# A change to a kernel

A Trainium2 kernel in raw Bass. Each change is traced through the code before it is run; then its result is given, and at the end why.

## The inputs

From the reference program:

~~~python
D_MODEL = 1024
BATCH = 1
SEQ = 512
DEPTH = 1
CHUNK = 64
HEAD_DIM = 64
D_RWKV = 512
D_ATT = 512
D_MIX = D_RWKV + D_ATT
N_RWKV_HEADS = D_RWKV // HEAD_DIM
N_ATT_HEADS = D_ATT // HEAD_DIM
LORA_W = 64
LORA_A = 64
N_LEFT_CHUNKS = 8
BAND = (N_LEFT_CHUNKS + 1) * CHUNK
REL_CLIP = 128
N_REL = CHUNK + REL_CLIP
RMS_EPS = 1e-6
GN_EPS = 64e-5
D_SHIFT = 4 * D_RWKV + LORA_W + LORA_A
D_IN = D_SHIFT + 4 * D_ATT
D_MIX_2 = D_MODEL
SSD_WIDTH = D_MIX_2 // 2
SSD_HEAD_DIM = 64
SSD_HEADS = SSD_WIDTH // SSD_HEAD_DIM
SSD_GROUPS = 2
SSD_STATE = 128
SSD_CONV = 4
SSD_CHUNK = 128
ATTN_WIDTH = D_MIX_2 // 4
ATTN_HEAD_DIM = 64
ATTN_HEADS = ATTN_WIDTH // ATTN_HEAD_DIM
ATTN_BLOCK = 128
CONV_WIDTH = D_MIX_2 - SSD_WIDTH - ATTN_WIDTH
CONV_KERNEL = 31
XBC_WIDTH = SSD_WIDTH + 2 * SSD_GROUPS * SSD_STATE
D_IN_2 = SSD_WIDTH + XBC_WIDTH + SSD_HEADS + 3 * ATTN_WIDTH + ATTN_HEADS + 2 * CONV_WIDTH
N_EXPERT_GROUPS = 4
EXPERTS_PER_GROUP = 8
TOP_K = 2
D_EXPERT = 512
def setup_inputs(seed=0):
    out = dict(first_inputs(seed))
    for name, value in second_inputs(seed + 1).items():
        if name != "x":
            out[name + "_2"] = value
    return out
def setup_inputs(seed=0):
    import zlib
    import numpy as np
    out = dict(_drawn_inputs(seed))
    spreads = {}
    factors = {'b_ada': 3.905,
     'w2': 4.417,
     'k_k': 8.0,
     'k_a': 5.31,
     'lnx_g': 4.336,
     'lnx_b': 8.0,
     'q_norm_g': 8.0,
     'k_norm_g': 8.0,
     'rel_bias': 5.151,
     'norm_mix_g_2': 6.496,
     'ssd_conv_b_2': 7.637,
     'ssd_d_2': 200.0,
     'ssd_norm_g_2': 7.919,
     'fox_f_bias_2': 3.531,
     'fox_norm_g_2': 8.0,
     'cm_conv_b_2': 8.0,
     'cm_ln_g_2': 8.0,
     'cm_ln_b_2': 8.0,
     'norm_ffn_g_2': 5.35,
     'b_router_group_2': 8.0,
     'b_router_expert_2': 8.0,
     'final_norm_g_2': 22.637}
    for name, (base, spread) in spreads.items():
        noise = np.random.default_rng([zlib.crc32(name.encode()), seed]).standard_normal(out[name].shape)
        drawn = base * np.exp(spread * noise) if base else spread * noise
        out[name] = jnp.asarray(drawn.astype(out[name].dtype))
    for name, factor in factors.items():
        out[name] = (out[name] * factor).astype(out[name].dtype)
    return out
~~~

## The kernel

This version passes the check below. Parts that the changes do not touch are left out, as marked.

~~~python
import concourse.bass as bass
from concourse import mybir
from contextlib import ExitStack
P = 128
SEQ, DM = 512, 1024
TT = SEQ // P
KD = DM // P
HD = 64
PAIRS = 4
D_RWKV = 512
N_REL = 192
REL_CLIP, REL_BACK = 128, 63
# ... lines 13 to 30 left out
def pack_columns(inputs):
    import numpy as np
    out = np.zeros((P, NCOLS), np.float32)
    for name, w in COLS:
        at = COL_AT[name]
        if name == "dtf_bias":
            out[0:8, at] = np.asarray(inputs["ssd_dt_bias_2"]).reshape(8)
            out[8:12, at] = np.asarray(inputs["fox_f_bias_2"]).reshape(4)
            continue
# ... lines 40 to 60 left out
def build_program(nc, A):
    fp32, i32, u32 = mybir.dt.float32, mybir.dt.int32, mybir.dt.uint32
    ALU, ACT, AX = mybir.AluOpType, mybir.ActivationFunctionType, mybir.AxisListType
    MUL, ADD, SUB, MAX, MIN = ALU.mult, ALU.add, ALU.subtract, ALU.max, ALU.min
    V, S, G, T = nc.vector, nc.scalar, nc.gpsimd, nc.tensor
    ctx = ExitStack()
    with ctx:
# ... lines 68 to 75 left out
        ident = sb("ident", [P, P])
        masks = sb("masks", [P, 4 * P])
        ones, head_ones = masks[:, 0:P], masks[:, P:2 * P]
# ... lines 79 to 84 left out
            def take(self, *shape):
                n = 1
                for d in shape:
                    n *= d
                assert self.at + n <= 36864, (self.at, n)
                a = arena[:, self.at:self.at + n]
                self.at += n
                if len(shape) == 2:
                    a = a.rearrange("p (a b) -> p a b", b=shape[1])
                elif len(shape) == 3:
                    a = a.rearrange("p (a b c) -> p a b c", b=shape[1], c=shape[2])
                return a
# ... lines 97 to 145 left out
        for p in range(PAIRS):
            q = p + 1 if p + 1 < PAIRS else None
            for c in range(TT):
                plan(("tok", p, c), "act")
# ... lines 150 to 179 left out
            plan(("akv", p), "act")
            if not q:
                plan(("va", 2), "act")
            plan(("TaT", p), "act")
# ... lines 184 to 306 left out
            def done(self, ins):
                self.n += 1
                ins.then_inc(self.sem, 1)
                self.eng.wait_ge(self.sem, self.n)
# ... lines 311 to 323 left out
        def full(ins):
            ins.then_inc(filled, 1)
            pe_next[0] += 1
        def take(eng, name):
            eng.wait_ge(filled, fill_at[name] + 1)
            return banks[bank_of[fill_at[name]]]
        def empty(eng, by, ins, name):
            assert given[by][name] == empty_next[by][0], name
            empty_next[by][0] += 1
            ins.then_inc(emptied[by], 1)
            eng.wait_ge(emptied[by], given[by][name])
# ... lines 335 to 353 left out
        alr = [phase.take(TT, 2, P) for _ in range(2)]
        er = phase.take(SEQ + P)
        tok = phase.take(TT, 4, P)
# ... lines 357 to 362 left out
        DmT = phase.take(8, P)
        ident_half = phase.take(HD)
        akv = phase.take(TT, 2, HD)
        TaT = phase.take(TT, P)
        Ut = phase.take(TT, P)
        Sb = phase.take(3, P)
# ... lines 369 to 377 left out
        fcol = [tiny(4) for _ in range(2)]
# ... lines 379 to 477 left out
        CH = lambda c: slice(c * P, (c + 1) * P)
# ... lines 479 to 517 left out
        def pool_block1(eng):
# ... lines 519 to 529 left out
            done(G.memset(ident[:, :], 0.0))
            done(G.memset(head_ones, 0.0))
# ... lines 532 to 539 left out
            done(G.memset(DmT[64:128, :, 0:HD], 0.0))
            done(G.memset(scan_mask.rearrange("p (c t) -> p c t", t=P)[:, :, 0:1], 0.0))
            done(G.memset(head_ones[0:64, 0:64], 1.0))
            done(G.memset(head_ones[64:128, 64:128], 1.0))
            done(G.affine_select(out=ident[:, :], in_=ident[:, :], compare_op=ALU.not_equal, fill=1.0,
# ... lines 545 to 563 left out
            done(G.tensor_copy(ident_half[0:64], ident[0:64, 0:HD]))
            done(G.tensor_copy(ident_half[64:128], ident[64:128, HD:P]))
# ... lines 566 to 651 left out
        def pe_hT_tile(i, t):
            T.wait_ge(s_xn, NORM0 + TT * (i - 1) + t + 1)
            for half in range(2):
                bank = fill(("hT", i, t, half))
                for j in range(4):
                    last = T.transpose(bank[:, CH(j)], xn_tiles[i - 1][t][:, 4 * half + j::KD], ident[:, :])
# ... lines 658 to 664 left out
        def pe_out(i, before_tile, first_tile=None, after_tile=None):
            for t in range(TT):
                before_tile(t)
                if not t and first_tile is not None:
                    first_tile()
                    continue
# ... lines 671 to 690 left out
        def pe_norm(i, ks):
            T.wait_ge(s_xn, i + 1)
            for k in ks:
                bank = fill(("hT", i, k))
                for t in range(TT):
                    last = T.transpose(bank[:, CH(t)], xn[:, t, k::KD], ident[:, :])
# ... lines 697 to 728 left out
        BK = lambda m: slice(m * HD, (m + 1) * HD)
        def gram_low(p):
# ... lines 731 to 733 left out
            for c in range(TT):
                for q in range(2):
                    for h in range(2):
                        r = slice(64 * h, 64 * h + 64)
                        last = T.matmul(two[h][64 * q:64 * q + 64, BK(c)], alr[p % 2][r, c, 0, BK(q)],
# ... lines 739 to 741 left out
        def gram_up(p, j, i, src):
            two = [fill(("gram", p, h, j), h) for h in range(2)]
            for u in range(2):
                c = 2 * i + u
                for h in range(2):
                    r = slice(64 * h, 64 * h + 64)
                    last = T.matmul(two[h][:, 256 * u:256 * u + 256], src[r, CH(c)],
                                    alr[p % 2][r, c, :, :].rearrange("p a t -> p (a t)"), start=True, stop=True)
                    if u:
                        full(last)
        def blocks(name, stat, mov, halves):
            bank = fill(name)
            for m in range(8):
                for q in halves:
                    r = slice(64 * q, 64 * q + 64)
                    last = T.matmul(bank[r, BK(m)], stat[r, m, :], mov[r, m, :], start=True, stop=True)
            full(last)
        def pe_block1(eng):
# ... lines 760 to 763 left out
            def key_norm(p):
                eng.wait_ge(s_sq, SQUARE["key", p])
                full(T.matmul(fill(("kk", p))[:, :], head_ones, t_rn, start=True, stop=True))
            def bonus(p):
                eng.wait_ge(s_bk, p + 1)
                full(T.matmul(fill(("bonus", p))[:, :], head_ones, t_bonus[p % 2], start=True, stop=True))
            def mean(p):
                wait_emptied(eng, ("Y", p))
                full(T.matmul(fill(("mean", p))[:, :], head_ones, t_y, start=True, stop=True))
            def variance(p):
                eng.wait_ge(s_sq, SQUARE["out", p])
                full(T.matmul(fill(("var", p))[:, :], head_ones, t_yn, start=True, stop=True))
# ... lines 776 to 782 left out
            for k in range(KD):
                for h in range(2):
                    last = T.matmul(banks[ADA_BANK][64 * h:64 * h + 64, 2 * k:2 * k + 2], mod_row[:, k::KD], ident[:, 32 * h::64], start=True, stop=True)
# ... lines 786 to 802 left out
            for p in range(PAIRS):
# ... lines 804 to 816 left out
                def ada_step():
                    if q:
                        pe_ada(2 + p, ada_k[0])
                        ada_k[0] += 1
                eng.wait_ge(s_ops, 3 * p + 1)
                for c in range(TT):
                    bank = fill(("tok", p, c))
                    for i, src in enumerate((alr[p % 2][:, c, 0, :], t_b[:, CH(c)], t_k2[:, CH(c)], sh[:, 2, CH(c)])):
                        last = T.transpose(bank[:, CH(i)], src, ident[:, :])
                    full(last)
                gram_low(p)
                gram_up(p, 1, 0, t_b)
                gram_up(p, 2, 1, t_b)
                if p:
                    mean(p - 1)
                if not q:
                    eng.wait_ge(s_mod, 5)
                ada_step()
                va_rows(1)
                for l in range(1, LEVELS - 1):
                    eng.wait_ge(s_lf, (LEVELS - 2) * p + l)
                    if l == 1:
                        eng.wait_ge(s_ops, 3 * p + 2)
                    else:
                        wait_emptied(eng, ("D", p, l - 1))
                    blocks(("W", p, l), Lfc[l % 2], Dc, (0, 1))
                    if l <= 4 and q:
                        pe_proj(("proj", q, PROJ_ORDER[l - 1]))
                    elif q and l == LEVELS - 2:
                        ada_step()
                    else:
                        va_rows(2 if l <= 4 else 1)
                    wait_emptied(eng, ("W", p, l))
                    if l > 1:
                        wait_emptied(eng, ("DT", p, l - 1))
                    else:
                        eng.wait_ge(s_ops, 3 * p + 3)
                    blocks(("D", p, l), Tc, Wc, (0, 1) if l < LEVELS - 2 else (0,))
                    blocks(("DT", p, l), Wc, Tc, (0, 1))
                    if l == 1:
                        gram_up(p, 3, 0, t_k2)
                        gram_up(p, 4, 1, t_k2)
                        if p:
                            variance(p - 1)
                        if q:
                            lora(q)
                    if l == 2 and q:
                        key_norm(q)
                    if l == LEVELS - 2 and q:
                        bonus(q)
                wait_emptied(eng, ("D", p, LEVELS - 2))
                bank = fill(("W", p, LEVELS - 1))
                for m in range(8):
                    last = T.matmul(bank[64:128, BK(m)], LbT[0:64, m, 0, HD:P], Dc[0:64, m, :], start=True, stop=True)
                full(last)
                ada_step()
                va_rows(1)
                wait_emptied(eng, ("W", p, LEVELS - 1))
                wait_emptied(eng, ("DT", p, LEVELS - 2))
                bank = fill(("DT", p, LEVELS - 1))
                for m in range(8):
                    last = T.matmul(bank[0:64, BK(m)], Wc[64:128, m, :], DmT[64:128, m, HD:P], start=True, stop=True)
                full(last)
                bank = fill(("akv", p))
                for c in range(TT):
                    for h in range(2):
                        last = T.matmul(bank[:, (2 * c + h) * HD:(2 * c + h + 1) * HD], LkT[:, 4 * h + c, 0, :],
                                        tok[:, c, 3, h * HD:(h + 1) * HD], start=True, stop=True)
                full(last)
                va_rows(1)
                wait_emptied(eng, ("DT", p, LEVELS - 1))
                bank = fill(("TaT", p))
                for c in range(TT):
                    for h in range(2):
                        last = T.matmul(bank[64 * h:64 * h + 64, CH(c)], tok[:, c, 0, h * HD:(h + 1) * HD],
                                        DmT[:, 4 * h + c, :], start=True, stop=True)
                full(last)
                ada_step()
                wait_emptied(eng, ("TaT", p))
                def out_chunk(c, bank):
# ... lines 897 to 904 stand in the diff
                for c in range(TT):
# ... lines 906 to 926 stand in the diff
                full(out_chunk(TT - 1, fill(("Y", p))))
                va_rows(1)
                assert ada_k[0] == (KD if q else 0)
                assert va_quarter[0] == (0 if q else TT * TT)
            mean(PAIRS - 1)
            pe_proj(("aproj", 0, 0))
            variance(PAIRS - 1)
            pe_proj(("aproj", 0, 1))
            def qk_sums(p):
                for j, n in enumerate(("qn", "kn")):
                    eng.wait_ge(s_asq, 2 * p + j + 1)
                    full(T.matmul(fill((n, p))[:, :], head_ones, asq[:, j, :], start=True, stop=True))
            def scores(p, t):
                n = (t + 1) * P
                if not t:
                    eng.wait_ge(s_qk, p + 1)
                two = [fill(("score", p, t, h), h) for h in range(2)]
                for h in range(2):
                    r = slice(64 * h, 64 * h + 64)
                    full(T.matmul(two[h][:, 0:n], qns[r, p % 2, CH(t)], kns[r, p % 2, 0:n], start=True, stop=True))
            def turn_probs(i, p, t):
                for h in range(2):
                    eng.wait_ge(s_prob, 2 * i + h + 1)
                    bank = fill(("PT", p, t, h))
                    for j in range(t + 1):
                        last = T.transpose(bank[:, CH(j)], sc[:, 2 * (i % 2) + h, CH(j)], ident[:, :])
                    full(last)
            def out_rows(i, p, t):
                for h in range(2):
                    wait_emptied(eng, ("PT", p, t, h))
                bank = fill(("O", p, t))
                for j in range(t + 1):
                    for h in range(2):
                        last = T.matmul(bank[64 * h:64 * h + 64, 0:P], va[:, j, (2 * p + h) * HD:(2 * p + h + 1) * HD],
                                        PTs[:, 2 * (i % 2) + h, CH(j)], start=j == 0, stop=j == t)
                full(last)
            def proj_part(name, bank, ks):
                w = chunk_ready(name)
                for k in ks:
                    last = T.matmul(bank[:, :], w[:, k, :], hT[:, k, :], start=k == 0, stop=k == KD - 1)
                if KD - 1 in ks:
                    full(last)
            def beside_scores(p, t):
                if p + 1 < PAIRS:
                    if t == 2:
                        qk_sums(p + 1)
                        proj_part(("aproj", p + 1, 2), begin(("aproj", p + 1, 2)), range(0, 4))
                    elif t < 2:
                        pe_proj(("aproj", p + 1, t))
                    else:
                        proj_part(("aproj", p + 1, 2), fill(("aproj", p + 1, 2)), range(4, KD))
                elif t < 2:
                    if not t:
                        eng.wait_ge(s_wo, 64)
                        eng.wait_ge(s_pair, PAIRS)
                        for u in range(TT):
                            wait_emptied(eng, ("O", PAIRS - 2, u)) if u < TT - 1 else None
                    pe_out_part(0, 0, t, begin(("out", 0, 0, t)), FIRST_K, True, False)
                elif t == 2:
                    wait_emptied(eng, ("O", PAIRS - 2, TT - 1))
                    wait_emptied(eng, ("O", PAIRS - 1, 0))
                    for half in range(2):
                        pe_out_part(0, 0, half, begin(("out", 0, 0, half)), LAST_K, False, True)
                else:
                    wait_emptied(eng, ("O", PAIRS - 1, 1))
                    pe_out_part(0, 1, 0, fill(("out", 0, 1, 0)), range(KD), True, True)
            FIRST_K, LAST_K = range(KD - 1), (KD - 1,)
            bank = begin(("aproj", 0, 2))
            proj_part(("aproj", 0, 2), bank, range(0, 4))
            qk_sums(0)
            proj_part(("aproj", 0, 2), fill(("aproj", 0, 2)), range(4, KD))
            scores(0, 0)
            for i, (p, t) in enumerate(STEPS_A):
                if i + 1 < len(STEPS_A):
                    scores(*STEPS_A[i + 1])
                beside_scores(p, t)
                turn_probs(i, p, t)
                if i:
                    out_rows(i - 1, *STEPS_A[i - 1])
            out_rows(len(STEPS_A) - 1, *STEPS_A[-1])
# ... lines 1007 to 1029 left out
        def act_block1(eng):
# ... lines 1031 to 1072 left out
            def decay_exp(p):
                eng.wait_ge(s_dec, p + 1)
                S.activation(t_exc, t_exc, ACT.Exp)
                S.activation(fcol[p % 2][:, 0:3], fcol[p % 2][:, 0:3], ACT.Exp)
# ... lines 1077 to 1096 left out
            for p in range(PAIRS):
                q = p + 1 if p + 1 < PAIRS else None
                for c in range(TT):
                    bank = take(S, ("tok", p, c))
                    empty(S, "act", S.activation(tok[:, c, :, :], b3(bank[:, :]), ACT.Copy), ("tok", p, c))
# ... lines 1102 to 1104 left out
                r = slice(0, 64)
# ... lines 1106 to 1114 left out
                for l in range(1, LEVELS):
                    r = slice(0 if l < LEVELS - 1 else 64, 128)
# ... lines 1117 to 1136 left out
                bank = take(S, ("akv", p))
                empty(S, "act", S.activation(akv.rearrange("p c h i -> p (c h i)"), bank[:, :], ACT.Copy), ("akv", p))
                if not q:
                    va_out(2)
                bank = take(S, ("TaT", p))
                empty(S, "act", S.activation(TaT.rearrange("p c t -> p (c t)"), bank[:, :], ACT.Copy), ("TaT", p))
                for c in range(TT):
                    bank = take(S, ("U", p, c))
                    empty(S, "act", S.activation(Ut[:, c, :], bank[:, 0:P], ACT.Copy), ("U", p, c))
# ... lines 1146 to 1251 left out
        def dve_block1(eng):
# ... lines 1253 to 1286 left out
            def decays(p):
# ... lines 1288 to 1293 left out
                dve.done(V.tensor_tensor(fcol[p % 2][:, 0:3], cum3[:, 0:3, P - 1], midf[:, 1:4], ADD))
# ... lines 1295 to 1300 left out
            def operands(p):
                a = alr[p % 2]
# ... lines 1303 to 1334 left out
            proj_shift(0, 0)
            proj_shift(0, 1)
            decay_clamp(0)
            proj_shift(0, 2)
            decays(0)
            key_norm_in(0)
            bonus_in(0)
            proj_shift(0, 3)
            operands(0)
            dve_ada(1)
            bonus_out(0)
            eye8 = ident_half.rearrange("p (o t) -> p o t", o=1).to_broadcast([P, 8, HD])
            tri2 = tri.rearrange("p (o a) t -> p o (a t)", o=1).to_broadcast([P, 2, 2 * P])
            def gram_masked(p, j, dst, i):
                for h in range(2):
                    bank = take(V, ("gram", p, h, j))
                    m = 4 * h + 2 * i
                    empty(V, "dve", V.tensor_tensor(dst[:, m:m + 2, :, :].rearrange("p m a t -> p m (a t)"),
                                                    b3(bank[:, :], 256), tri2, MUL), ("gram", p, h, j))
            def level_add(p, l):
                for n, dst in (("D", Dc), ("DT", Tc)):
                    bank = take(V, (n, p, l))
                    empty(V, "dve", V.tensor_tensor(dst, b3(bank[:, :], HD), dst, ADD), (n, p, l))
            for p in range(PAIRS):
                q = p + 1 if p + 1 < PAIRS else None
                for h in range(2):
                    bank = take(V, ("gram", p, h, 0))
                    empty(V, "dve", V.tensor_tensor(Dc[:, 4 * h:4 * h + 4, :], b3(bank[:, 0:256], HD),
                                                    level_lo[:, 0:HD].rearrange("p (o t) -> p o t", o=1).to_broadcast([P, TT, HD]), MUL),
                          ("gram", p, h, 0))
                dve.done(V.tensor_tensor(Dc, Dc, eye8, ADD))
                eng.sem_inc(s_ops, 1)
                if p:
                    eng.wait_ge(s_lf, (LEVELS - 2) * p)
                r = slice(64, 128)
                for i in range(2):
                    for h in range(2):
                        two = b3(take(V, ("gram", p, h, 1 + i))[:, :], 256)
                        m = 4 * h + 2 * i
                        last = V.tensor_copy(LTc[r, m:m + 2, :], two[r, :, r])
                dve.done(last)
                eng.sem_inc(s_lt, 1)
                eng.wait_ge(s_lt, 2 * p + 2)
                dve.done(V.tensor_tensor(Tc, LTc, level_up[:, 0:1, 0:HD].to_broadcast([P, 8, HD]), MUL))
                dve.done(V.tensor_tensor(Tc, Tc, eye8, ADD))
                eng.sem_inc(s_ops, 1)
                gram_masked(p, 1, LbT, 0)
                gram_masked(p, 2, LbT, 1)
                if p:
                    center(p - 1)
                level_add(p, 1)
                gram_masked(p, 3, LkT, 0)
                gram_masked(p, 4, LkT, 1)
                if q:
                    proj_shift(q, 0)
                if p:
                    pair_out(p - 1)
                if q:
                    decay_clamp(q)
                level_add(p, 2)
                if q:
                    key_norm_in(q)
                    proj_shift(q, 1)
                    decays(q)
                    bonus_in(q)
                level_add(p, 3)
                if q:
                    proj_shift(q, 2)
                    operands(q)
                level_add(p, 4)
                if q:
                    proj_shift(q, 3)
                l = LEVELS - 2
                bank = take(V, ("D", p, l))
                empty(V, "dve", V.tensor_tensor(Dc[0:64], b3(bank[0:64, :], HD), Dc[0:64], ADD), ("D", p, l))
                bank = take(V, ("DT", p, l))
                V.tensor_tensor(DmT[0:64, :, 0:HD], b3(bank[0:64, :], HD), Tc[0:64], ADD)
                empty(V, "dve", V.tensor_tensor(DmT[64:128, :, HD:P], b3(bank[64:128, :], HD), Tc[64:128], ADD), ("DT", p, l))
                if q:
                    bonus_out(q)
# ... lines 1415 to 1423 stand in the diff
                    dve_ada(2 + p)
            center(PAIRS - 1)
            pair_out(PAIRS - 1)
            eng.wait_ge(s_const, C_BIAS)
            def qk_normed(p):
                eng.wait_ge(s_arn, 2 * p + 2)
                V.scalar_tensor_tensor(qns[:, p % 2, :], aq[:, 0, :], qneg8, asq[:, 0, :], MUL, MUL)
                dve.done(V.scalar_tensor_tensor(kns[:, p % 2, :], aq[:, 1, :], col("k_norm_g"), asq[:, 1, :], MUL, MUL))
                eng.sem_inc(s_qk, 1)
            def gate_clamped(p):
                eng.wait_ge(s_aeg, p + 1)
                dve_clamp(("agate", p), aegs[:, p % 2, :])
            def gate_made(p):
                dve_sigmoid(("agate", p))
                dve.done(V.tensor_tensor(aegs[:, p % 2, :], aegs[:, p % 2, :], aq[:, 2, :], MUL))
                eng.sem_inc(s_aegate, 1)
            def scores(i, p, t):
                n = (t + 1) * P
                for h in range(2):
                    u = 2 * (i % 2) + h
                    name = ("score", p, t, h)
                    bank = take(V, name)
                    empty(V, "dve", V.tensor_tensor_reduce(
                        out=sc[:, u, 0:n], in0=bank[:, 0:n], in1=bias[:, 2 * p + h, 512 - n:512], scale=1.0,
                        scalar=3.0e38, op0=ADD, op1=MIN, accum_out=nmx[:, u:u + 1]), name)
                    eng.sem_inc(s_smax, 1)
            def probs(i, t):
                n = (t + 1) * P
                both = slice(2 * (i % 2), 2 * (i % 2) + 2)
                eng.wait_ge(s_pexp, 2 * i + 2)
                dve.done(V.reciprocal(rrec[:, both], rsum[:, both]))
                for h in range(2):
                    u = 2 * (i % 2) + h
                    dve.done(V.tensor_scalar(sc[:, u, 0:n], sc[:, u, 0:n], rrec[:, u:u + 1], None, MUL))
                    eng.sem_inc(s_prob, 1)
            def out_rows(p, t):
                name = ("O", p, t)
                bank = take(V, name)
                empty(V, "dve", V.tensor_tensor(yT[:, 4 + p, CH(t)], bank[:, 0:P], aegs[:, p % 2, CH(t)], MUL), name)
            qk_normed(0)
            scores(0, 0, 0)
            gate_clamped(0)
            for i, (p, t) in enumerate(STEPS_A):
                if i + 1 < len(STEPS_A):
                    scores(i + 1, *STEPS_A[i + 1])
                probs(i, t)
                if not t:
                    gate_made(p)
                if p + 1 < PAIRS:
                    if t == 2:
                        qk_normed(p + 1)
                    if t == 3:
                        gate_clamped(p + 1)
                elif not t:
                    eng.wait_ge(s_modld, 16 * 4)
                    dve_gain(1, "norm_mix_g_2")
                    dve_gain(2, "norm_ffn_g_2")
                    eng.wait_ge(s_gateB, 16)
                elif t == 2:
                    dve_out_half(0, 0, 0, gateB, asq[:, 0, :])
                    dve_out_half(0, 0, 1, gateB, asq[:, 0, :])
                elif t == 3:
                    dve_out_half(0, 1, 0, gateB, asq[:, 0, :])
                if i:
                    out_rows(*STEPS_A[i - 1])
                    if STEPS_A[i - 1][1] == TT - 1:
                        eng.sem_inc(s_pairA, 1)
            out_rows(*STEPS_A[-1])
            eng.sem_inc(s_pairA, 1)
            dve_xn_tile(1, 0)
            for t, half in OUT0:
                dve_out_half(0, t, half, gateB, asq[:, 0, :])
                if half == 1 and t == 1 or half == 0:
                    dve_hT_tile(1, t - 1)
                if half:
                    dve_xn_tile(1, t)
            dve_hT_tile(1, TT - 1)
        def dve_out_half(i, t, half, gate, tmp):
            name = ("out", i, t, half)
            cs = slice(512 * half, 512 * half + 512)
# ... lines 1504 to 1585 left out
        def pool_block2(eng):
# ... lines 1587 to 1595 left out
            done(G.tensor_copy(ident16, ident[:, :]))
# ... lines 1597 to 1785 left out
        def pe_block2(eng):
            for i in range(2):
                pe_proj(("glu_a", i))
                if not i:
                    wait_emptied(eng, ("fvd", TT - 1))
                    bank = fill(("dtf",))
                    for t in range(TT):
                        last = T.matmul(bank[0:12, CH(t)], dt_rows[:, t, :], ident[:, :], start=True, stop=True)
# ... lines 1794 to 1800 left out
            for c in range(TT):
                for a, src in ((0, L12), (1, AC12)):
                    last = T.transpose(bank[:, (2 * c + a) * 12:(2 * c + a + 1) * 12], src[:, CH(c)], ident[0:12, 0:12])
# ... lines 1804 to 1806 left out
            def scores(i):
# ... lines 1808 to 1810 left out
                for h in range(2):
                    r = slice(64 * h, 64 * h + 64)
# ... lines 1813 to 1815 left out
            def turn_probs(i):
                t = STEPS_F[i][1]
                for h in range(2):
                    eng.wait_ge(s_fprob, 2 * i + h + 1)
                    bank = fill(("fPT", i, h))
                    for j in range(t + 1):
                        last = T.transpose(bank[:, CH(j)], fsc[:, 2 * (i % 2) + h, CH(j)], ident[:, :])
# ... lines 1823 to 1843 left out
            for n in range(TT):
                bank = fill(("xtok", n))
                for i in range(4):
                    last = T.transpose(bank[:, CH(i)], xc[:, i, CH(n)], ident[:, :])
# ... lines 1848 to 1855 left out
            for n in range(2):
                bank = fill(("btok", n))
                for u in range(2):
                    for g in range(2):
                        last = T.transpose(bank[:, CH(2 * u + g)], xc[:, 4 + g, CH(2 * n + u)], ident[:, :])
# ... lines 1861 to 1951 left out
        def dve_block2(eng):
# ... lines 1953 to 2044 left out
            def probs(i):
                n = (STEPS_F[i][1] + 1) * P
                two = slice(2 * (i % 2), 2 * (i % 2) + 2)
# ... lines 2048 to 2305 left out
        tiles = [Tile(u, yflat[0:MT, 1024 * u:1024 * u + 1024], hflat[:, 512 * u:512 * u + 512],
                      hflat[:, 1536 + 256 * u:1792 + 256 * u], yflat[:, 3072 + 256 * u:3328 + 256 * u],
                      hflat[:, 2304 + 512 * u:2816 + 512 * u]) for u in range(U)]
# ... lines 2309 to 2470 left out
        def pe_experts(eng):
# ... lines 2472 to 2476 left out
            def turn_rows(tile, steps, n, turn, bank=0, bank_free=False):
# ... lines 2478 to 2481 left out
                for k in range(KD):
                    last = T.transpose(banks[bank][:, MT * k:MT * k + MT], tile.xg[:, k::KD], ident[0:MT, 0:MT])
# ... lines 2484 to 2493 left out
            def turn_hidden(tile, steps, n):
                eng.wait_ge(steps.hid, n + 1)
                for j in range(2):
                    last = T.transpose(banks[4][:, CH(j)], tile.hid[:, CH(j)], ident[:, :])
# ... lines 2498 to 2506 left out
            def turn_last_hot():
                eng.wait_ge(s_routed, 3)
                for t in range(TT):
                    for q in range(2):
                        turned = T.matmul(banks[6][MT * q:MT * q + MT, CH(t)], last_hot[:, t, :], ident[:, :], start=True, stop=True)
# ... lines 2512 to 2568 left out
            def add_x(t, stop):
                for half in range(2):
                    ins = T.matmul(sum_banks[t][half][:, :], ident[:, :], X[:, t, 512 * half:512 * half + 512],
                                   start=not stop, stop=stop)
                return ins
            def add_last(t, start, stop):
                for half in range(2):
                    r = slice(MT * half, MT * half + MT)
# ... lines 2577 to 2644 left out
        def dve_experts(eng):
# ... lines 2646 to 2669 left out
            def body(it, u, e):
                begun, last = isinstance(e, int) and e == U, isinstance(e, int) and e == NE - 1
                it0, u0 = before(it, u)
                if last:
                    rows_gated(tiles[u0], first, u0, e - 1, it0)
                    for k in range(2):
                        dve.done(V.tensor_scalar(diag[:, k, :], ident[:, :], wts[:, k, TT - 1:TT], None, MUL))
# ... lines 2677 to 2725 left out
        def dve_final(eng):
            eng.wait_ge(s_copied, 2)
            for t in range(TT):
                eng.wait_ge(s_r3, t + 1)
                for half in range(2):
                    c = slice(512 * half, 512 * half + 512)
# ... lines 2732 to 2796 left out
~~~

## The check

Each version is built for the chip and then run in the instruction-level simulator with its race detector on. The run must end, and the outputs must be finite and agree with the reference within bounds. A version can fail by a data race, a semaphore race, a deadlock, NaN or inf, wrong values, a read of memory that it has not written, or a refusal by the build. The simulator fills memory that was never written with NaN and refuses most reads of bytes that still belong to an earlier tile. The race detector takes semaphore waits and drains, with what follows from them, as order. Queue order serves between TensorE's matmuls and transposes, except in the row-tile case below; on another engine it does not order a compute instruction's write after an earlier compute instruction's read, whatever the distance. It also counts as data races, when nothing orders them, two engines on one PSUM bank and 32-partition quadrant, reads included; two matmuls from different row tiles of one tiling mode into one bank and quadrant; and two Pool instructions in which different Q7 cores both read or both write the same 16 partitions, the cores being counted from each operand's start partition. A wait on an engine's compute instruction covers its earlier compute instructions. Most reads of SBUF or PSUM bytes last written under another tensor's name are refused, padding included.

## Change 1, to the kernel above

~~~diff
--- before.py
+++ after.py
@@ -897,8 +897,9 @@
                     for h in range(2):
                         o = bank[64 * h:64 * h + 64, CH(c)]
                         hd = slice(h * HD, (h + 1) * HD)
+                        r = slice(64 * h, 64 * h + 64)
                         if c:
-                            T.matmul(o, Sb[:, c - 1, hd], alr[p % 2][:, c, 1, :], start=True, stop=False)
+                            T.matmul(o, Sb[r, c - 1, 0:HD], alr[p % 2][r, c, 1, :], start=True, stop=False)
                         T.matmul(o, Ut[:, c, hd], LbT[:, 4 * h + c, 1, :], start=not c, stop=False)
                         last = T.matmul(o, tok[:, c, 3, hd], LkT[:, 4 * h + c, 1, :], start=False, stop=True)
                     return last
@@ -906,21 +907,25 @@
                     if c:
                         wait_emptied(eng, ("S", p, c - 1))
                     bank = fill(("U", p, c))
+                    for h in range(2 if c else 0):
+                        r = slice(64 * h, 64 * h + 64)
+                        T.matmul(bank[:, h * HD:(h + 1) * HD], TaT[r, c, :], Sb[r, c - 1, 0:HD], start=True, stop=False)
                     for h in range(2):
                         o = bank[:, h * HD:(h + 1) * HD]
-                        if c:
-                            T.matmul(o, TaT[:, c, :], Sb[:, c - 1, h * HD:(h + 1) * HD], start=True, stop=False)
                         last = T.matmul(o, DmT[:, 4 * h + c, :], akv[:, c, h, :], start=not c, stop=True)
                     full(last)
                     if c + 1 < TT:
                         bank = fill(("S", p, c))
-                        if c:
-                            T.matmul(bank[:, 0:P], ident[:, :], Sb[:, c - 1, :], start=True, stop=False)
-                        T.matmul(bank[:, 0:P], tok[:, c, 2, :], tok[:, c, 3, :], start=not c, stop=False)
+                        for h in range(2):
+                            hd = slice(h * HD, (h + 1) * HD)
+                            T.matmul(bank[64 * h:64 * h + 64, 0:HD], tok[:, c, 2, hd], tok[:, c, 3, hd], start=True, stop=False)
                         ada_step()
                         va_rows(1)
                         wait_emptied(eng, ("U", p, c))
-                        full(T.matmul(bank[:, 0:P], tok[:, c, 1, :], Ut[:, c, :], start=False, stop=True))
+                        for h in range(2):
+                            hd = slice(h * HD, (h + 1) * HD)
+                            last = T.matmul(bank[64 * h:64 * h + 64, 0:HD], tok[:, c, 1, hd], Ut[:, c, hd], start=False, stop=True)
+                        full(last)
                         out_chunk(c, fill(("Y", p), 2 * (TT - 1 - c) - 1))
                 ada_step()
                 wait_emptied(eng, ("U", p, TT - 1))
@@ -1415,9 +1420,15 @@
                 bank = take(V, ("DT", p, LEVELS - 1))
                 empty(V, "dve", V.tensor_copy(DmT[0:64, :, HD:P], b3(bank[0:64, :], HD)), ("DT", p, LEVELS - 1))
                 for c in range(TT - 1):
+                    f = fcol[p % 2][:, c:c + 1]
+                    if c:
+                        dve.done(V.tensor_scalar(Sb[:, c, HD:P], Sb[:, c - 1, 0:HD], f, None, MUL))
                     bank = take(V, ("S", p, c))
-                    empty(V, "dve", V.scalar_tensor_tensor(Sb[:, c, :], bank[:, 0:P], fcol[p % 2][:, c:c + 1], head_ones, MUL, MUL),
-                          ("S", p, c))
+                    if c:
+                        last = V.scalar_tensor_tensor(Sb[:, c, 0:HD], bank[:, 0:HD], f, Sb[:, c, HD:P], MUL, ADD)
+                    else:
+                        last = V.tensor_scalar(Sb[:, c, 0:HD], bank[:, 0:HD], f, None, MUL)
+                    empty(V, "dve", last, ("S", p, c))
                 eng.wait_ge(s_yg, p + 1)
                 dve_clamp(("gate", p), t_g)
                 if q:
~~~

### Trace

1. Diff hunks, in order.
 - `out_chunk`: a new `r`. The state matmul reads `Sb[r, c - 1, 0:HD]` and `alr[p % 2][r, c, 1, :]` (K = 64) instead of all 128 rows; the target is still `o` in bank Y.
 - U fill: for c > 0, two matmuls with `TaT[r, c, :]` and `Sb[r, c - 1, 0:HD]` into `bank[:, h * HD:(h + 1) * HD]`, start=True, both issued before the loop with `DmT`/`akv`.
 - S fill: the identity carry matmul is gone. Four matmuls go to `bank[64 * h:64 * h + 64, 0:HD]`, two opening and two closing; `full(last)` comes once.
 - VectorE: `f`, a scaled copy of the previous state into `Sb[:, c, HD:P]`, then the update into `Sb[:, c, 0:HD]`; the `head_ones` mask is dropped.

2. State layout. Before, `Sb[:, c, :]` was a 128x128 block masked by `head_ones`, with head h on rows 64h..64h+63 and columns 64h..64h+63. Now head h occupies rows 64h..64h+63, columns 0:64. The S matmul with stationary `tok[:, c, 2, hd]` (64 columns) and moving `tok[:, c, 3, hd]` gives the 64x64 diagonal block of head h at partitions 64h. Values and placement agree, and `bank[:, 0:HD]` is written on all 128 partitions.

3. Recurrence. Old: S_c = f·(S_{c-1} + kv + TU). New: `Sb[:, c, HD:P]` = f·S_{c-1}, then bank·f + that. Algebraically the same. For c = 0 the `tensor_scalar` gives f·bank. `scalar_tensor_tensor` has one PSUM tensor input (`bank`) and one SBUF tensor input, which is allowed, since the Trainium skill's PSUM page limits a VectorE instruction to one PSUM tensor. All starts are at partition 0.

4. VectorE order on Sb. Does c = 1 read `Sb[:, 0, 0:HD]` before it lands? The c = 0 write goes through `empty`, which ends in `eng.wait_ge(emptied[by], given[by][name])`, so it has completed. The scratch write is under `dve.done`, which waits too. At the next pair, the scratch overwrite follows the previous pair's last read, whose `empty` also waited. TensorE never reads columns HD:P now. That closes the scratch.

5. Is the move of the `fcol` read ahead of `take(V, ("S", p, c))` harmful? It applies only when c > 0, and c = 0 has already passed its own take and used column 0 of the same `fcol[p % 2]`. Columns 0:3 are produced together by one `S.activation(fcol[p % 2][:, 0:3], ...)`, so any order serving column 0 serves columns 1 and 2.

6. Overwrite of `Sb[:, 0, 0:HD]` at pair p+1 while TensorE might still read pair p's. The write comes after `take(V, ("S", p+1, 0))`, and that fill's last matmul comes after every pair p matmul on TensorE. Matmuls complete in program order by the TensorE page. Closed.

7. S bank, written bits. Opening matmul h = 0 clears partitions 0:64 of the bank, h = 1 clears 64:128. The Trainium skill's PSUM page puts a clear at bank x quadrants written, so neither touches the other. The closing matmuls (start=False) add. Both contract K = 128, thus use all rows: no row tiles arise. One `full` after the last closing matmul covers all four.

8. `out_chunk`, c = 1. h = 0: K rows 0:64, output partitions 0:64. h = 1: K rows 64:128, output partitions 64:128. Different row tiles, but quadrants {0,1} and {2,3}. The following `Ut` and `tok` matmuls use K = 128, another tiling mode. Within each h the sequence is start, add, add on its own quadrants before the next c opens. No collision and no lost bit there.

9. U bank, c = 0. `range(2 if c else 0)` is empty; the two `DmT` matmuls have start=True, K = 128. Head 0 is complete when head 1's start clears the bits. Same as before.

10. U bank, c = 1, pair 0. Issue order now:
 - M0: `TaT[0:64, 1, :]`, `Sb[0:64, 0, 0:HD]` → `bank[:, 0:64]`, start=True.
 - M1: `TaT[64:128, 1, :]`, `Sb[64:128, 0, 0:HD]` → `bank[:, 64:128]`, start=True.
 - M2: `DmT[:, 1, :]` → `bank[:, 0:64]`, start=False.
 - M3: `DmT[:, 5, :]` → `bank[:, 64:128]`, start=False.
 
 Operand starts are legal: partition 0 or 64 for both sides. The stationary operand has 128 columns, so each output spans partitions 0:128, all four quadrants.

11. Are M0 and M1 ordered? M0 sits in row tile 0 and M1 in row tile 64, both of the 64-row x 128-column mode, with the same bank and same four quadrants. There is no wait between them; the loop holds only the two `T.matmul` calls. Disjoint columns do not help: the Trainium skill's PSUM page says two TensorE writes from different row tiles of one tiling mode into one bank x quadrant raise a collision, and queue order is not accepted between two such writes. Other code with this operand split, `gram_up` and `scores`, uses `two[h]`, a bank per head; `blocks` and `out_chunk` send each half to its own partitions. Here neither separation exists. The old form had K = 128 for every U matmul. This conflict stands.

12. Written bits in the same bank. M0 sets bits for columns 0:64. M1's start clears the whole 2 KiB bank on all four quadrants and sets only columns 64:128. M2, start=False, finds columns 0:64 clear and overwrites instead of adding. Head 0's U therefore loses the TaT·S term for c = 1, 2, 3, every pair. M3 adds properly. In the old order each head's start was followed at once by its own add, so nothing was lost. A second fault, in the even heads.

13. Does it hang or go non-finite? Fill and empty counts are unchanged: one `full` for U, one for S, one for Y. The names and waits `("S", p, c - 1)` and `("U", p, c)` are kept, and `ada_step`/`va_rows` calls remain in place. The removed identity matmul carried no wait.

14. Ranking. Both faults lie at pair 0, chunk 1. The M0/M1 pair touches one bank and the same quadrants from two row tiles with nothing between them, on every schedule, and is met during the run. The lost accumulation comes only with M2, after both. The forecast is a data race on the U bank, with the lost accumulation as the fault behind it.

Verdict before the run: it fails with a data race (chance of passing: 3 in 100).

### Result

The version failed with a data race.

~~~text
PsumBankConflict: PSUM bank conflict (core 0): PE WRITE(bank4) and the earlier PE WRITE(bank4) both use PSUM bank 4, partitions 0-31, and nothing orders them: the earlier instruction is PE instruction #519 and engine PE is only synchronized with PE instructions through #514. PSUM collision: two Tensor Engine matmuls from different row tiles (stationary operands at SBUF partitions 0 and 64, tiling mode 64x128) write the same PSUM bank quadrant (partitions 0-127 and 0-127) without ordering. The PE array runs different row tiles of one tiling mode concurrently; on trn2 this is NRT error 1004 (PSUM_COLLISION) at 4 or more fp32 columns per matmul and silently wrong sums at 1-2 columns.
Prior Instruction I-4811 :  PE Matmult wait:S[psum_emptied_by_dve]>=28 out=[dt.float32@bank4_set:[[512, 128], [1, 64]]] in=[dt.float32@arena_set+31940:[[36864, 64], [1, 64]], dt.float32@arena_set+31044:[[36864, 64], [1, 128]]] start_tensor_calc=True stop_tensor_calc=False tile_size=(64, 128) tile_position=(0, 0) 
Current Instruction I-4812 :  PE Matmult out=[dt.float32@bank4_set+64:[[512, 128], [1, 64]]] in=[dt.float32@arena_set+2391236:[[36864, 64], [1, 64]], dt.float32@arena_set+2390340:[[36864, 64], [1, 128]]] start_tensor_calc=True stop_tensor_calc=False tile_size=(64, 128) tile_position=(64, 0) 
~~~

## Trying a fix

Step 11 found it: instructions I-4811 and I-4812, tile positions (0, 0) and (64, 0) in mode 64x128, are its M0 and M1 in bank 4. Step 12's lost bits sit behind it. U needs K = 128 and each head's add directly after its start, hence a block-diagonal `Sb`.

~~~diff
--- before.py
+++ after.py
@@ -900,5 +900,5 @@
                         r = slice(64 * h, 64 * h + 64)
                         if c:
-                            T.matmul(o, Sb[r, c - 1, 0:HD], alr[p % 2][r, c, 1, :], start=True, stop=False)
+                            T.matmul(o, Sb[r, c - 1, hd], alr[p % 2][r, c, 1, :], start=True, stop=False)
                         T.matmul(o, Ut[:, c, hd], LbT[:, 4 * h + c, 1, :], start=not c, stop=False)
                         last = T.matmul(o, tok[:, c, 3, hd], LkT[:, 4 * h + c, 1, :], start=False, stop=True)
@@ -908,9 +908,8 @@
                         wait_emptied(eng, ("S", p, c - 1))
                     bank = fill(("U", p, c))
-                    for h in range(2 if c else 0):
-                        r = slice(64 * h, 64 * h + 64)
-                        T.matmul(bank[:, h * HD:(h + 1) * HD], TaT[r, c, :], Sb[r, c - 1, 0:HD], start=True, stop=False)
                     for h in range(2):
                         o = bank[:, h * HD:(h + 1) * HD]
+                        if c:
+                            T.matmul(o, TaT[:, c, :], Sb[:, c - 1, h * HD:(h + 1) * HD], start=True, stop=False)
                         last = T.matmul(o, DmT[:, 4 * h + c, :], akv[:, c, h, :], start=not c, stop=True)
                     full(last)
@@ -1423,10 +1422,13 @@
                     f = fcol[p % 2][:, c:c + 1]
                     if c:
-                        dve.done(V.tensor_scalar(Sb[:, c, HD:P], Sb[:, c - 1, 0:HD], f, None, MUL))
+                        dve.done(V.tensor_scalar(Sb[:, c, :], Sb[:, c - 1, :], f, None, MUL))
                     bank = take(V, ("S", p, c))
-                    if c:
-                        last = V.scalar_tensor_tensor(Sb[:, c, 0:HD], bank[:, 0:HD], f, Sb[:, c, HD:P], MUL, ADD)
-                    else:
-                        last = V.tensor_scalar(Sb[:, c, 0:HD], bank[:, 0:HD], f, None, MUL)
+                    for h in range(2):
+                        hd = slice(h * HD, (h + 1) * HD)
+                        hr = slice(64 * h, 64 * h + 64)
+                        if c:
+                            last = V.scalar_tensor_tensor(Sb[hr, c, hd], bank[hr, 0:HD], fcol[p % 2][hr, c:c + 1], Sb[hr, c, hd], MUL, ADD)
+                        else:
+                            last = V.scalar_tensor_tensor(Sb[:, c, hd], bank[:, 0:HD], f, head_ones[:, hd], MUL, MUL)
                     empty(V, "dve", last, ("S", p, c))
                 eng.wait_ge(s_yg, p + 1)
~~~

U now has only full-row matmuls, and each head adds before the next start clears bits. Chunk 0 zeroes the off-diagonal blocks, and scaling carries those zeros on. The early write of `Sb[:, c, :]` follows the take of S chunk 0, which covers the previous pair's reads. New risks are the in-place update on partitions 64:128 and a hidden fault in the 64-column S bank or `out_chunk`; both looked sound when recounted. Chance of passing: 87 in 100.

The patched version passed the check.

The pass confirms that full-row U matmuls over a block-diagonal `Sb` end the conflict, with outputs within bounds; the patched version was not run on a chip. The patch cures the fault. K = 128 was one way to do so and not a need of U: two K = 64 matmuls with a bank per head would not meet either. Nor must an add come directly after its start, only before another start in the same bank and quadrants. The patch gives up K = 64 in U, the 64-column state layout and the mask-free chunk 0, but keeps the 64-column S bank, the K = 64 state matmul of `out_chunk` and the removed identity matmul. No hunk was tested alone.

## Why change 1 failed

The deciding rule is in the Trainium skill's PSUM page: two TensorE writes from different row tiles of one tiling mode may not meet unordered in one bank and quadrant, and disjoint columns do not separate them. Before the change, `TaT[:, c, :]` with K = 128 and the masked block-diagonal `Sb` kept row tiles out of U. A chip would be harmed too: 64 fp32 columns per matmul is above the 4 at which error 1004 is measured. This kernel on a chip: not run.

The trace in hindsight. Step 11 decided it, and it holds: M0 and M1 are the reported pair. The result settles that disjoint columns and queue order do not save them, and the new S matmuls of chunk 0, which run earlier, drew no report.

Step 12's second fault was never shown by a run, since the first ended the check. The patched version removes it as well: head 0's add comes before head 1's `start=True` clears the bank's bits. Step 5 rested on the printed `decay_exp` line, while the lines that order it with VectorE are partly left out.

To carry over. When a K = 128 block-diagonal matmul is split into two K = 64 matmuls at partitions 0 and 64, check that their outputs lie in different banks or quadrants, or that a wait or an explicit drain orders the two. The same holds for any two matmuls from different row tiles of one tiling mode. Check as well that a second `start=True` in the same bank and quadrants does not come before the first group's last add.
